# A change to a kernel

A Trainium2 kernel in raw Bass. Each change is traced through the code before it is run; then its result is given, and at the end why.

## The inputs

From the reference program:

~~~python
D_MODEL = 1024
BATCH = 1
SEQ = 256
DEPTH = 2
HEAD_DIM = 64
SWA_HEADS = 8
SWA_KV_HEADS = 2
SWA_WINDOW = 128
SWA_BLOCK = SWA_WINDOW
RWKV_HEADS = 8
RWKV_DIM = RWKV_HEADS * HEAD_DIM
RWKV_W_LORA = 64
RWKV_A_LORA = 64
RWKV_G_LORA = 128
RWKV_GN_EPS = 64e-5
NSA_HEADS = 16
NSA_KV_HEADS = 4
CMP_LEN = 32
CMP_STRIDE = 16
CMP_HIDDEN = 256
SEL_LEN = 64
N_SEL = 8
NSA_WINDOW = 256
NSA_QBLOCK = 64
N_BRANCH = 3
D_FF = 2816
CONV_WIDTH = 3
NORM_EPS = 1e-6
N_EVEN = (DEPTH + 1) // 2
N_ODD = DEPTH // 2
SWA_Q_COLS = SWA_HEADS * HEAD_DIM
SWA_KV_COLS = SWA_KV_HEADS * HEAD_DIM
SWA_COLS = SWA_Q_COLS + 2 * SWA_KV_COLS
RWKV_SPLITS = (RWKV_DIM, RWKV_DIM, RWKV_DIM, RWKV_W_LORA, RWKV_A_LORA, RWKV_G_LORA)
RWKV_COLS = sum(RWKV_SPLITS)
HY_COLS = SWA_COLS + RWKV_COLS
HY_OUT = SWA_Q_COLS + RWKV_DIM
NSA_KV_COLS = NSA_KV_HEADS * HEAD_DIM
NSA_SPLITS = (NSA_HEADS * HEAD_DIM,) + (NSA_KV_COLS,) * 6 + (NSA_HEADS * N_BRANCH,)
NSA_COLS = sum(NSA_SPLITS)
N_MIXERS = 2
def setup_inputs(seed=0):
    out = dict(first_inputs(seed))
    for name, value in second_inputs(seed + 1).items():
        if name != "x":
            out[name + "_2"] = value
    return out
def setup_inputs(seed=0):
    import zlib
    import numpy as np
    out = dict(_drawn_inputs(seed))
    spreads = {}
    factors = {'swa_sinks': 2.867,
     'rwkv_ln_b': 5.994,
     'nsa_cmp_pos_k': 8.0,
     'ffn_conv_b': 6.701,
     'b_mod_2': 2.996,
     'ssd_conv_b_2': 8.0,
     'ssd_d_2': 8.0,
     'ssd_norm_g_2': 4.263,
     'mla_q_norm_g_2': 8.0,
     'mla_kv_norm_g_2': 8.0,
     'mla_w_uq_2': 2.71,
     'mla_q_head_g_2': 8.0,
     'mla_k_head_g_2': 8.0}
    for name, (base, spread) in spreads.items():
        noise = np.random.default_rng([zlib.crc32(name.encode()), seed]).standard_normal(out[name].shape)
        drawn = base * np.exp(spread * noise) if base else spread * noise
        out[name] = jnp.asarray(drawn.astype(out[name].dtype))
    for name, factor in factors.items():
        out[name] = (out[name] * factor).astype(out[name].dtype)
    return out
~~~

## The kernel

This version passes the check below. Parts that the changes do not touch are left out, as marked.

~~~python
import math
from contextlib import ExitStack
import numpy as np
import concourse.bass as bass
from concourse import mybir
F32 = mybir.dt.float32
F32R = mybir.dt.float32r
I32 = mybir.dt.int32
ALU = mybir.AluOpType
ACT = mybir.ActivationFunctionType
AXX = mybir.AxisListType.X
P = 128
T = 256
NT = T // P
# ... lines 15 to 18 left out
HD = 64
EPS = 1e-6
BIG = 1e30
CHUNK = 1024
RING = 4
SLOT = 3 * CHUNK
# ... lines 25 to 32 left out
    out, at, pos = [], {}, 0
# ... lines 34 to 36 left out
        at[name] = (pos, a.shape[1])
# ... lines 38 to 100 left out
    params, at, pos = [], {}, 0
# ... lines 102 to 105 left out
        at[name] = (pos, a.shape[1])
# ... lines 107 to 188 left out
class Progress:
    def __init__(self, sem):
        self.sem, self.n = sem, 0
    def count(self, _ins):
        self.n += 1
        return (self.sem, self.n)
SLAB = 100672
H_AT, W_AT, R_AT = 0, 16384, 49152
OUT_AT = (R_AT + 24576, (R_AT, R_AT + 8192, R_AT + 16384))
def build(nc, dram, out, pat, cat):
    V, A, E, G = nc.vector, nc.scalar, nc.tensor, nc.gpsimd
    ctx = ExitStack()
    with ctx:
# ... lines 202 to 218 left out
        htok_at = htok_base - slab_base
# ... lines 220 to 225 left out
        early_in = ctx.enter_context(nc.semaphore("early_in"))
# ... lines 227 to 245 left out
        ident = early[:, 0:P]
# ... lines 247 to 251 left out
        def bank(b):
            return psum[:, b, :]
        def banks(b, n):
            return psum[:, b:b + n, :].rearrange("p b n -> p (b n)")
        class Region:
            made = 0
            def __init__(self, at, end=SLAB):
                self.at, self.end = at, end
            def take(self, n, dt=F32):
                Region.made += 1
                ap = nc.alloc_sbuf_tensor_at(f"buf{Region.made}", [P, n], dt, offset=slab_base + self.at)
                self.at += (4 * n + 31) // 32 * 32
                assert self.at <= self.end
                return ap[:, :]
# ... lines 266 to 268 left out
        def vl(ins):
            p = dve.count(ins)
            V.wait_ge(*p)
            return p
# ... lines 273 to 280 left out
        go = (early_in, 16)
# ... lines 282 to 287 left out
        def _(_e):
            V.memset(eps_col, EPS)
            vl(V.memset(one_col, 1.0).then_inc(dve.sem, 1))
            V.wait_ge(*go)
        cols_set = (dve.sem, dve.n)
        @block.scalar
        def _(_e):
            A.wait_ge(*cols_set)
            al(A.activation(table_col, one_col, ACT.Sqrt).then_inc(act.sem, 1))
            A.wait_ge(*go)
        @block.tensor
        def _(_e):
            E.wait_ge(*go)
        class Ring:
# ... lines 302 to 304 left out
            rows = 0
# ... lines 306 to 323 left out
        def load_row(n):
            free = Ring.row_free
            Ring.rows += 1
            @block.sync
            def _(sp):
                sp.wait_ge(*free)
                sp.dma_start(rowb[:, :], dram["rows"][n]).then_inc(row_in, 16)
            return (row_in, 16 * Ring.rows)
        def rstd_of(ss, n, scale, eps, ready):
            @block.vector
            def _(_e):
                V.wait_ge(*ready)
                Ring.p = vl(V.tensor_scalar(ss, ss, scale, eps, ALU.mult, ALU.add).then_inc(dve.sem, 1))
            @block.scalar
            def _(_e):
                A.wait_ge(*Ring.p)
                Ring.p = act.count(A.activation(ss, ss, ACT.Sqrt).then_inc(act.sem, 1))
# ... lines 341 to 345 left out
        def whole(ap):
            return ap.bitcast(F32)
        def halves(at, n):
            return Region(at).take(2 * n * T, F32R).rearrange("p (a k t) -> p a k t", a=2, k=n)
        def chunk_parts(at):
            return Region(at).take(2 * CHUNK, F32R).rearrange("p (a w) -> p a w", a=2)
        def load_table(func):
            @block.scalar
            def _(_e):
                al(A.activation(table_col, one_col, func).then_inc(act.sem, 1))
        PASSES = ((0, 0), (0, 1), (1, 0))
        def add_normed(done, row):
# ... lines 358 to 360 left out
            def _(_e):
                for t in range(NT):
                    A.wait_ge(*done[t])
# ... lines 364 to 376 left out
        def add_gated(done, row):
            added = []
            @block.vector
            def _(_e):
                V.wait_ge(*row)
                for t in range(NT):
                    V.wait_ge(*done[t])
# ... lines 384 to 386 left out
        def norm_transpose(gain, shift, added, parts, bias=None):
            sx = small[:, NT:2 * NT]
            roots, scaled, moved, evacs, ready = [], [], [], [], []
# ... lines 390 to 405 left out
            def turn(ks, t, half):
                @block.tensor
                def _(_e):
                    E.wait_ge(*scaled[t + half])
                    for k in ks:
# ... lines 411 to 413 left out
                        if t:
                            moved.append(pe.count(ins.then_inc(pe.sem, 1)))
            def bring(k):
                @block.scalar
                def _(_e):
                    A.wait_ge(*moved[k])
# ... lines 420 to 422 left out
            def split(kk):
                @block.vector
                def _(_e):
                    V.wait_ge(*evacs[kk.stop - 1])
                    vl(V.tensor_copy(parts[:, 0, kk, :], hT[:, kk, :]).then_inc(dve.sem, 1))
                    p = dve.count(V.tensor_tensor(parts[:, 1, kk, :], hT[:, kk, :], whole(parts[:, 0, kk, :]),
                                                  ALU.subtract).then_inc(dve.sem, 1))
# ... lines 430 to 459 left out
        def split_chunk(raw, parts, full, free):
            @block.scalar
            def _(_e):
# ... lines 463 to 465 left out
                Ring.p = act.count(A.activation(parts[:, 0, :], raw, ACT.Copy).then_inc(act.sem, 1))
            @block.vector
            def _(_e):
                V.wait_ge(*Ring.p)
                V.wait_ge(*full)
                Ring.p = dve.count(V.tensor_tensor(parts[:, 1, :], raw, whole(parts[:, 0, :]),
                                                   ALU.subtract).then_inc(dve.sem, 1))
            return Ring.p
        def projection(name, n, h, tokens=(), widths={}, wide=()):
            wp = [chunk_parts(W_AT + 8192 * c) for c in range(3)]
# ... lines 476 to 481 left out
            def prepare(c):
# ... lines 483 to 487 left out
                raw = slot_ap(s, SLOT)[:, (c % 3) * CHUNK:(c % 3 + 1) * CHUNK]
# ... lines 489 to 501 left out
            def main(evac, h_pts):
                freed = [()] * 4
                done = []
                first = 0
                if 0 not in tokens:
                    first = 2
                    @block.tensor
                    def _(_e):
                        for c in range(2):
                            E.wait_ge(*made[c][2])
                        for k in range(KC):
                            E.wait_ge(*h_pts[k])
                            for c in range(2):
# ... lines 515 to 518 left out
                                if k == KC - 1:
                                    done.append(pe.count(ins.then_inc(pe.sem, 1)))
                    wp_free[0:2] = [done[0]], [done[1]]
                    freed[0] = evac(0, bank(4), done[0])
                for c in range(first, n):
                    prepare(c + 1)
                    s, raw, point_w = made[c]
                    b = bank(4 + c % 4)
                    @block.tensor
                    def _(_e):
# ... lines 529 to 553 left out
                        else:
                            w = wp[c % 3].rearrange("p a (k n) -> p a k n", k=KC)
                            for k in range(KC):
                                for n_, (wa, ha) in enumerate(PASSES):
                                    ins = E.matmul(b[:, 0:T], w[:, wa, k, :], h[:, ha, k, :], start=k + n_ == 0,
                                                   stop=k == KC - 1 and n_ == 2)
                        done.append(pe.count(ins.then_inc(pe.sem, 1)))
                    if c in tokens:
                        Ring.used[s] = Ring.used[s][-1:] + [done[c]] if c % 3 else [done[c]]
                    else:
                        wp_free[c % 3] = [done[c]]
                    if c and c - 1 not in wide:
                        freed[(c - 1) % 4] = evac(c - 1, bank(4 + (c - 1) % 4), done[c - 1])
                    if c - 1 in wide:
                        evac(c - 1, None, None)
                    if c - 2 in wide:
                        freed[(c - 2) % 4] = freed[(c - 1) % 4]
# ... lines 571 to 581 stand in the diff
                while len(self.loads) * 3 < min(last, self.n):
                    k = 3 * len(self.loads)
                    m = min(3, self.n - k)
                    self.loads.append(load(dram[self.name][k:k + m], m))
            def chunk(self, k):
                s, full = self.loads[k // 3]
                return s, slot_ap(s, SLOT)[:, (k % 3) * D:(k % 3 + 1) * D], full
            def w_high(self, k, free=None):
                _s, raw, full = self.chunk(k)
# ... lines 591 to 607 stand in the diff
                def _(_e):
                    for point in ready + self.p_free[k % 4]:
                        A.wait_ge(*point)
                    self.lhs_high_at[k] = act.count(A.activation(self.parts[:, 0, k % 4, :], self.lhs[:, k, :], ACT.Copy).then_inc(act.sem, 1))
            def lhs_low(self, k):
                @block.vector
                def _(_e):
# ... lines 615 to 638 stand in the diff
                steps.w_free, steps.p_free = [ready] * 3, [ready] * 4
            Ring.mod_free = [ready] * 4
            for k in range(n):
                steps.load_to(k + 1)
                if k == n - 7:
                    steps.load_to(n)
                    nxt["load_a"]()
                if k == n - 4:
                    nxt["load_b"]()
                if k >= first:
                    if k not in steps.lhs_at:
                        steps.lhs_high(k, [] if feed is None else [feed(k)])
                        steps.lhs_low(k)
                    if k not in steps.w_at:
                        steps.w_high(k)
                        steps.w_low(k)
                    steps.product(k)
                if k == n - 4:
                    nxt["pre_a"](ready)
                if k == n - 2:
                    nxt["pre_b"](ready)
            load_table(ACT.Sqrt)
            return steps.done
# ... lines 662 to 670 left out
        def ffn(name, gain, shift, conv=None, row=None, gate=None, mods=range(0)):
# ... lines 672 to 688 left out
            def mod_weights(c):
# ... lines 690 to 692 left out
                free = Ring.mod_free[z]
# ... lines 694 to 700 left out
            def split_up(j, free):
# ... lines 702 to 707 left out
                for g in range(2):
                    part = slice(g * CHUNK, (g + 1) * CHUNK)
                    raw = slot_ap(s, SLOT)[:, part]
                    @block.scalar
                    def _(_e):
                        Ring.p = act.count(A.activation(wu[j % 2][:, 0, part], raw, ACT.Copy).then_inc(act.sem, 1))
                    @block.vector
                    def _(_e):
                        V.wait_ge(*full)
                        V.wait_ge(*Ring.p)
                        up_split[j, g] = dve.count(V.tensor_tensor(wu[j % 2][:, 1, part], raw, whole(wu[j % 2][:, 0, part]),
                                                                   ALU.subtract).then_inc(dve.sem, 1))
            def split_down(j, free):
                s, full = slot[j]
                raw = slot_ap(s, SLOT)[:, 2 * CHUNK:]
                @block.scalar
                def _(_e):
                    for point in free:
                        A.wait_ge(*point)
                    Ring.p = act.count(A.activation(wd[j % 2][:, 0, :], raw, ACT.Copy).then_inc(act.sem, 1))
                @block.vector
                def _(_e):
                    V.wait_ge(*Ring.p)
                    down_split[j] = dve.count(V.tensor_tensor(wd[j % 2][:, 1, :], raw, whole(wd[j % 2][:, 0, :]),
                                                              ALU.subtract).then_inc(dve.sem, 1))
# ... lines 733 to 817 left out
            def hidden(j, step):
# ... lines 819 to 846 left out
                def _(_e):
# ... lines 848 to 853 left out
                    hid[j] = dve.count(V.tensor_tensor(hr[z][:, 1, :], hf[z], whole(hr[z][:, 0, :]),
                                                       ALU.subtract).then_inc(dve.sem, 1))
# ... lines 856 to 905 left out
        def attention(units, keys, ready, at, swap=0):
# ... lines 907 to 930 left out
            def exponentials(n, u):
# ... lines 932 to 938 left out
                def _(_e):
                    V.wait_ge(*u["scores"])
                    V.wait_ge(*state["p_free"][n % 3])
# ... lines 942 to 950 left out
                    if u.get("sinks") is not None:
                        vl(V.tensor_tensor(mx, mx, u["sinks"], ALU.max).then_inc(dve.sem, 1))
                        vl(V.tensor_tensor(xtra, u["sinks"], mx, ALU.subtract).then_inc(dve.sem, 1))
# ... lines 954 to 1044 left out
        def hybrid():
            h = halves(H_AT, KC)
            load_a, load_b, pre_a, pre_b, project = projection("w_hy_in", 21, h, tokens=(20,))
            def run(h_pts, nxt):
                return hybrid_run(h_pts, project, nxt)
            return dict(load_a=load_a, load_b=load_b, pre_a=pre_a, pre_b=pre_b, run=run, gain=early[:, P:P + KC], shift=None, h=h)
        def hybrid_run(h_pts, project, nxt):
            ar = Region(R_AT)
            r_, k_, v_, ld_, cum_, a_, g_, kk_, bon_ = (ar.take(4 * T) for _ in range(9))
# ... lines 1054 to 1060 stand in the diff
            omka = small[:, 32:36]
            hn = small[:, 64:80]
            qT = htok_[:, 0:4 * T].rearrange("p (c t) -> p c t", c=4)
# ... lines 1064 to 1067 left out
            r, k, v, ld, cum, a, g, kk, bon, t1, t2 = (
                z.rearrange("p (c t) -> p c t", c=4) for z in (r_, k_, v_, ld_, cum_, a_, g_, kk_, bon_, t1_, t2_))
            vt, bt, kt = (z.rearrange("p (t d) -> p t d", t=NT) for z in (vt_, bt_, cum_))
            decay = -math.exp(-0.5)
            two = [slice(o * HD, (o + 1) * HD) for o in range(2)]
# ... lines 1073 to 1081 left out
            def beside(c):
# ... lines 1083 to 1126 left out
                if c == 7:
# ... lines 1128 to 1132 left out
                    def _(_e):
                        V.wait_ge(*at["cum"])
                        at["prev"] = dve.count(V.tensor_tensor(t1_, cum_, ld_, ALU.subtract).then_inc(dve.sem, 1))
# ... lines 1136 to 1158 left out
                if c == 10:
                    @block.scalar
                    def _(_e):
                        A.wait_ge(*at["norm"])
                        at["root"] = act.count(A.activation(hn, bank(2)[:, 0:16], ACT.Sqrt).then_inc(act.sem, 1))
# ... lines 1164 to 1202 left out
                if c == 14:
                    @block.vector
                    def _(_e):
                        V.wait_ge(*at["blend"])
                        V.wait_ge(*at["kk"])
                        at["k"] = dve.count(V.tensor_tensor(k_, k_, bon_, ALU.mult).then_inc(dve.sem, 1))
# ... lines 1209 to 1227 left out
                if c == 16:
                    @block.vector
                    def _(_e):
                        V.wait_ge(*at["k"])
                        at["rk"] = dve.count(V.tensor_tensor(bon_, r_, k_, ALU.mult).then_inc(dve.sem, 1))
# ... lines 1233 to 1262 left out
            def evac(c, b, p):
# ... lines 1264 to 1291 left out
                free = (Ring.q,)
                beside(c)
                return free
# ... lines 1295 to 1300 stand in the diff
            for gq in range(2):
                for t in range(NT):
                    u = dict(branch=0, scale=1.0, slopes=slopes[4 * gq:4 * gq + 4], sinks=sinks[:, 4 * gq:4 * gq + 4],
# ... lines 1304 to 1308 left out
                             out=oT[:, 2 * gq:2 * gq + 2, t * P:(t + 1) * P])
# ... lines 1310 to 1318 left out
            Q = low.take(4 * T).rearrange("p (t d) -> p t d", t=NT)
            assert low.at <= H_AT + 20736
            LM = t1_.rearrange("p (m s) -> p m s", m=16)
            MV = t2_.rearrange("p (t d) -> p t d", t=NT)
# ... lines 1323 to 1332 left out
            def gram(lhs, rhs, first):
                done = []
                for o in range(2):
                    for n in range(8):
                        for hb in range(2):
                            tok = slice(n // 4 * P + hb * HD, n // 4 * P + (hb + 1) * HD)
                            ins = E.matmul(bank(first + o)[two[hb], n * HD:(n + 1) * HD], lhs[two[o], n % 4, tok],
                                           rhs[two[o], n % 4, tok], start=True, stop=True)
                    done.append(pe.count(ins.then_inc(pe.sem, 1)))
# ... lines 1342 to 1379 left out
            x_ready, lm_read = [None] * 2, [None] * 2
            lt_pts, lm_pts, xt_ready = [None] * 2, [None] * 2, [None] * 2
# ... lines 1382 to 1393 left out
            def _(_e):
                for u in units[2:4]:
                    A.wait_ge(*u["summed"])
                    swa_out = act.count(A.activation(u["out"], bank(6 + u["group"])[:, 0:2 * P].rearrange("p (c n) -> p c n", c=2),
                                                     ACT.Copy).then_inc(act.sem, 1))
# ... lines 1399 to 1404 stand in the diff
                    if lm_read[o] is not None:
                        V.wait_ge(*lm_read[o])
                    V.wait_ge(*lt_pts[o])
                    lm_pts[o] = dve.count(V.tensor_tensor(LM[:, half[o], :], LT[:, half[o], :], eight(levt[:, l, :]),
# ... lines 1409 to 1445 left out
            for l in range(1, LEVELS):
                t_pts, upd = [], []
                for o in range(2):
                    @block.tensor
                    def _(_e):
                        E.wait_ge(*lm_pts[o])
# ... lines 1452 to 1454 left out
                        lm_read[o] = blocks(bank(o), o, LM, X)
                    @block.scalar
                    def _(_e):
                        A.wait_ge(*lm_read[o])
                        if l > 1:
# ... lines 1460 to 1465 stand in the diff
                        A.wait_ge(crow_in, 16)
                        al(A.activation(crow[:, :], crow[:, :], ACT.Silu).then_inc(act.sem, 1))
# ... lines 1468 to 1493 left out
                if l in extra:
                    lhs, rhs, mask, dst, made = extra[l]
                    @block.tensor
                    def _(_e):
# ... lines 1498 to 1500 left out
                        at["gram"] = gram(lhs, rhs, 6)
                    @block.vector
                    def _(_e):
                        for point in swa_read:
                            V.wait_ge(*point)
                        for o in range(2):
                            V.wait_ge(*at["gram"][o])
# ... lines 1508 to 1513 stand in the diff
                        E.wait_ge(*tok_done)
                        E.wait_ge(*at["MT"])
                        for t in range(NT):
                            for point in bank_free[6 + t]:
                                E.wait_ge(*point)
                            for h_ in range(8):
                                for hb in range(2):
                                    hc = slice(h_ * HD, (h_ + 1) * HD)
                                    ins = E.matmul(bank(6 + t)[two[hb], hc], MT[two[hb], mat(t, h_), :], vt[two[hb], t, hc],
                                                   start=True, stop=True)
                            at["MV", t] = pe.count(ins.then_inc(pe.sem, 1))
                    @block.scalar
                    def _(_e):
                        for t in range(NT):
                            A.wait_ge(*at["MV", t])
                            at["mv"] = act.count(A.activation(MV[:, t, :], bank(6 + t), ACT.Copy).then_inc(act.sem, 1))
                            bank_free[6 + t] = [at["mv"]]
                    @block.vector
                    def _(_e):
                        V.wait_ge(*at["bon"])
                        V.wait_ge(*at["g"])
                        for c in range(4):
                            at["bb"] = dve.count(V.scalar_tensor_tensor(bon[:, c, :], bon[:, c, :], prm("ln_b")[:, c:c + 1],
                                                                       g[:, c, :], ALU.add, ALU.mult).then_inc(dve.sem, 1))
                    @block.scalar
                    def _(_e):
                        A.wait_ge(*at["bon"])
# ... lines 1541 to 1547 stand in the diff
                E.wait_ge(*at["mv"])
                E.wait_ge(*xt_ready[0])
                E.wait_ge(*xt_ready[1])
                for t in range(NT):
# ... lines 1552 to 1554 left out
                    for h_ in range(8):
                        for hb in range(2):
                            hc = slice(h_ * HD, (h_ + 1) * HD)
                            ins = E.matmul(bank(t)[two[hb], hc], XT[two[hb], mat(t, h_), :], MV[two[hb], t, hc],
# ... lines 1559 to 1565 left out
                    at["Q", t] = pe.count(ins.then_inc(pe.sem, 1))
            for t in range(NT):
                @block.scalar
                def _(_e):
                    A.wait_ge(*at["W", t])
                    if t == 0:
                        A.wait_ge(*lm_read[0])
                        A.wait_ge(*lm_read[1])
                    at["w", t] = act.count(A.activation(W[:, t, :], bank(t), ACT.Copy).then_inc(act.sem, 1))
                @block.vector
                def _(_e):
# ... lines 1577 to 1587 stand in the diff
                t, hb, _tok = tokens_of(q4)
                for h_ in range(8):
                    c, o, hc = h_ // 2, h_ % 2, slice(h_ * HD, (h_ + 1) * HD)
                    E.matmul(H[q4][two[o], c, :], kt[two[hb], t, hc], vt[two[hb], t, hc], start=True, stop=False)
                    ins = E.matmul(H[q4][two[o], c, :], bt[two[hb], t, hc], W[two[hb], t, hc], start=False, stop=True)
                return pe.count(ins.then_inc(pe.sem, 1))
            def through_q(q4, dst, rhs):
                t, hb, _tok = tokens_of(q4)
                for h_ in range(8):
                    ins = E.matmul(dst[q4][two[h_ % 2], h_ // 2, :], Q[two[hb], t, h_ * HD:(h_ + 1) * HD], rhs(t, hb, h_),
# ... lines 1598 to 1610 left out
            GT = [None] + [T2[:, 4 * n:4 * n + 4, :] for n in range(2)]
# ... lines 1612 to 1626 left out
            def _(_e):
                V.wait_ge(*at["H", 0])
                at["S", 0] = dve.count(V.tensor_tensor(ST[0], H[0], decayed(0), ALU.mult).then_inc(dve.sem, 1))
                V.wait_ge(*at["H", 1])
                V.wait_ge(*at["S", 0])
                at["sum"] = dve.count(V.tensor_tensor(ST[1], H[1], ST[0], ALU.add).then_inc(dve.sem, 1))
                at["r", 1] = dve.count(V.tensor_tensor(R[0], RS[1], rh[:, :, tokens_of(1)[2]], ALU.add).then_inc(dve.sem, 1))
            @block.scalar
            def _(_e):
# ... lines 1636 to 1641 stand in the diff
                state_sum(2)
                E.wait_ge(*at["q", 1])
                at["H", 2] = through_q(2, RS, a1_of)
                E.wait_ge(*at["S", 0])
                at["G", 2] = through_q(2, G, bt_of)
                E.wait_ge(*at["gt", 1])
                at["R", 3] = through_q(3, RS, a1_of)
            @block.scalar
            def _(_e):
                A.wait_ge(*at["G", 2])
                at["gt", 2] = act.count(A.activation(GT[2], G[2], ACT.Copy).then_inc(act.sem, 1))
            for n in range(1, 4):
                t, hb, tok = tokens_of(n)
                @block.tensor
                def _(_e):
                    E.wait_ge(*at["S", n - 1])
                    if n < 3:
# ... lines 1659 to 1665 stand in the diff
                        at["own", 0] = own_output(0)
                        at["own", 1] = own_output(1)
                    else:
# ... lines 1669 to 1672 left out
                        else:
                            todo = (3,)
                        for q4 in todo:
# ... lines 1676 to 1682 stand in the diff
                def _(_e):
# ... lines 1684 to 1690 stand in the diff
                        V.wait_ge(*at["S", 1])
                        at["sum"] = dve.count(V.tensor_tensor(ST[2], H[2], ST[1], ALU.add).then_inc(dve.sem, 1))
                        V.wait_ge(*at["R", 3])
# ... lines 1694 to 1701 stand in the diff
            for t in range(NT):
                @block.scalar
# ... lines 1704 to 1709 stand in the diff
                def _(_e):
                    V.wait_ge(*moved[t])
                    V.wait_ge(*at["y", 2 * t + 1])
                    y = yc[rows, t].rearrange("p (c o) i -> p c o i", o=2)
# ... lines 1714 to 1720 stand in the diff
                                                                     ALU.mult, ALU.add).then_inc(dve.sem, 1)))
                @block.scalar
                def _(_e):
                    A.wait_ge(*centered[t])
                    squared.append(act.count(A.activation(sq[:, t], yc[:, t], ACT.Square).then_inc(act.sem, 1)))
            for t in range(NT):
                @block.vector
                def _(_e):
                    V.wait_ge(*squared[t])
                    vl(V.tensor_reduce(sq_sums[:, t, :], sq[:, t], AXX, ALU.add).then_inc(dve.sem, 1))
# ... lines 1731 to 1733 left out
                def _(_e):
                    A.wait_ge(*Ring.q)
                    roots.append(act.count(A.activation(sq_sums[:, t, :], sq_sums[:, t, :], ACT.Sqrt).then_inc(act.sem, 1)))
            for t in range(NT):
                @block.vector
                def _(_e):
                    V.wait_ge(*roots[t])
                    vl(V.reciprocal(sq_sums[:, t, :], sq_sums[:, t, :]).then_inc(dve.sem, 1))
                    Ring.q = dve.count(V.tensor_tensor(yc[:, t], yc[:, t], over_heads(sq_sums[:, t, :]), ALU.mult).then_inc(dve.sem, 1))
                @block.tensor
                def _(_e):
# ... lines 1745 to 1752 stand in the diff
                def _(_e):
# ... lines 1754 to 1763 stand in the diff
            load_a, load_b, pre_a, pre_b, project = projection("w_ns_in", 21, h, tokens=(16,), widths={16: 48}, wide=(17, 19))
            def run(h_pts, nxt):
                return nsa_run(h_pts, project, nxt)
            return dict(load_a=load_a, load_b=load_b, pre_a=pre_a, pre_b=pre_b, run=run, gain=prm("mix_pre_g1"), shift=None, h=h)
        def nsa_run(h_pts, project, nxt):
            row_point = load_row(2)
            ar = Region(W_AT + 24576)
            qx_at = ar.at
            qx = ar.take(16 * T).rearrange("p (h t) -> p h t", h=16)
            k_at = ar.at
# ... lines 1774 to 1781 left out
            raw = [ar.take(T) for _ in range(2)]
# ... lines 1783 to 1797 left out
            oT = hT
# ... lines 1799 to 1818 left out
            def swap(kv, half):
                dst, g0, z = (kc2, vc2)[kv], 2 * half, raw[half]
                @block.scalar
                def _(_e):
                    A.wait_ge(*at["raw"])
# ... lines 1824 to 1921 left out
            def short_max(t):
                mx = cst_[:, 32 * t:32 * t + 16]
                @block.vector
                def _(_e):
# ... lines 1926 to 1930 left out
                    at["short_max", t] = dve.count(V.tensor_tensor(cs[t], cs[t], spread(mx.rearrange("p (h o) -> p h o", o=1), [P, 16, 16]),
                                                                   ALU.subtract).then_inc(dve.sem, 1))
# ... lines 1933 to 1948 left out
            def short_turn(t, free):
                @block.tensor
                def _(_e):
                    E.wait_ge(*at["short_norm", t])
                    E.wait_ge(*free)
# ... lines 1954 to 2064 left out
            scored, s_free, made, normed, p_free, turned = {}, {}, {}, {}, {}, {}
# ... lines 2066 to 2096 left out
            def exponentials(n):
# ... lines 2098 to 2106 left out
                def _(_e):
                    A.wait_ge(*at["max"])
                    if n >= 3:
                        A.wait_ge(*p_free[n - 3])
# ... lines 2111 to 2126 left out
            def turn(n):
                s, blocks_ = s_buf[n % 3], units[n][2] + 1
                @block.tensor
                def _(_e):
# ... lines 2131 to 2136 left out
                    p_free[n] = pe.count(ins.then_inc(pe.sem, 1))
            def turn_copy(n):
                z = group_of(n)
                @block.scalar
                def _(_e):
                    A.wait_ge(*p_free[n])
# ... lines 2143 to 2226 left out
            ready = [(act.sem, act.n), (dve.sem, dve.n), (pe.sem, pe.n)]
            done = out_project(steps, ready, nxt, feed, 3)
# ... lines 2229 to 2238 left out
        def ssd_run(h_pts, project, nxt):
# ... lines 2240 to 2308 left out
            def beside(c):
# ... lines 2310 to 2367 left out
                if c == 17:
                    @block.vector
                    def _(_e):
                        V.wait_ge(*at["cum"])
                        at["acum"] = vl(V.tensor_copy(acum, bank(0)[:, 0:2 * P]).then_inc(dve.sem, 1))
                        at["bias"] = dve.count(V.tensor_tensor(
                            bias.rearrange("p (a n) -> p a n", a=4), u1.rearrange("p (a n) -> p a n", a=4),
                            acum.rearrange("p (a n) -> p a n", a=4)[:, :, 0:32], ALU.subtract).then_inc(dve.sem, 1))
# ... lines 2376 to 2397 left out
                        at["rows"] = dve.count(V.tensor_tensor(sel[0:64, :], ident[0:64, 0:32], ident[0:64, 32:64],
                                                               ALU.add).then_inc(dve.sem, 1))
# ... lines 2400 to 2464 left out
            sq = [ar.take(T) for _ in range(2)]
# ... lines 2466 to 2476 left out
            def rows(h):
                q = h % 2
                @block.tensor
                def _(_e):
                    if h >= 2:
                        E.wait_ge(*x_free[h - 2])
                    else:
                        E.wait_ge(*at["masks"])
                        E.wait_ge(*at["rows"])
# ... lines 2486 to 2542 left out
            def square(c):
                @block.scalar
                def _(_e):
# ... lines 2546 to 2548 left out
                    sq_made[c] = act.count(A.activation(sq[c % 2], xb[:, c, :], ACT.Square).then_inc(act.sem, 1))
# ... lines 2550 to 2590 left out
            def _(_e):
                A.wait_ge(*at["ms"])
                at["rms"] = act.count(A.activation(rs, rs, ACT.Sqrt).then_inc(act.sem, 1))
# ... lines 2594 to 2620 left out
            done = out_project(steps, scanned, nxt, feed)
# ... lines 2622 to 2631 left out
        def mla_run(h_pts, project, nxt):
# ... lines 2633 to 2647 left out
            sq = [ar.take(512) for _ in range(2)]
# ... lines 2649 to 2657 left out
            oT = hT
            at = {}
            two = lambda z: z.rearrange("p (t n) -> p t n", t=NT)
            over_t = lambda z: spread(z.rearrange("p (o n) -> p o n", o=1), [P, NT, z.shape[1]])
            @block.vector
            def _(_e):
# ... lines 2664 to 2673 left out
                for dst, quarter in ((sinr, 0.0), (cosr, 0.25)):
                    vl(V.tensor_scalar(rn, ang, 1.0 / two_pi, quarter, ALU.mult, ALU.add).then_inc(dve.sem, 1))
# ... lines 2676 to 2715 left out
            def split_kv(n):
                s, full = k_loads[n // 2]
                free = [at["kv", n - 2]] if n >= 2 else [at["h_done"]]
# ... lines 2719 to 2742 left out
            def k_squares(n):
                for t in range(NT):
                    z = (2 * n + t) % 2
                    @block.scalar
                    def _(_e):
# ... lines 2748 to 2750 left out
                        at["k_sq", n, t] = act.count(A.activation(sq[z], bank(KV_BANKS[n][t]), ACT.Square).then_inc(act.sem, 1))
# ... lines 2752 to 2783 left out
            def rope_k():
                @block.vector
                def _(_e):
# ... lines 2787 to 2793 left out
                    vl(V.tensor_tensor(kr[:, :, 0:16], kr[:, :, 0:16], r, ALU.subtract).then_inc(dve.sem, 1))
# ... lines 2795 to 2895 left out
            def split_q(m):
                s, full = q_loads[m // 2]
                raw = slot_ap(s, SLOT)[:, (m % 2) * 1536:(m % 2 + 1) * 1536].rearrange("p (k n) -> p k n", k=3)
# ... lines 2899 to 2997 left out
            scored, s_free, made, normed, p_free, turned, summed, o_free, done_at = ({} for _ in range(9))
# ... lines 2999 to 3138 left out
            ready = [(act.sem, act.n), (dve.sem, dve.n), (pe.sem, pe.n)]
            done = out_project(steps, ready, nxt, feed, 3)
# ... lines 3141 to 3184 left out
~~~

## The check

Each version is built for the chip and then run in the instruction-level simulator with its race detector on. The run must end, and the outputs must be finite and agree with the reference within bounds. A version can fail by a data race, a semaphore race, a deadlock, NaN or inf, wrong values, a read of memory that it has not written, or a refusal by the build. The simulator fills memory that was never written with NaN and refuses most reads of bytes that still belong to an earlier tile.

## Change 1, to the kernel above

~~~diff
--- before.py
+++ after.py
@@ -571,11 +571,13 @@
                 evac(n - 1, bank(4 + (n - 1) % 4), done[n - 1])
             return lambda: fetch(0), lambda: fetch(1), pre_a, pre_b, main
         class OutSteps:
-            def __init__(self, name, n, lhs, parts_at, wp_at):
+            def __init__(self, name, n, lhs, parts_at, wp_at, turns=None):
                 self.name, self.n, self.lhs = name, n, lhs
                 self.parts = halves(parts_at, 4)
-                self.wp = [chunk_parts(a) for a in wp_at]
-                self.w_free, self.p_free = [[go]] * 3, [[go]] * 4
+                self.wp = [[Region(a).take(CHUNK, F32R) for a in pair] if isinstance(pair, tuple)
+                           else [chunk_parts(pair)[:, a, :] for a in range(2)] for pair in wp_at]
+                self.turns = [k % 3 for k in range(n)] if turns is None else turns
+                self.w_free, self.p_free = [[go]] * len(wp_at), [[go]] * 4
                 self.loads, self.done = [], []
                 self.w_high_at, self.w_at, self.lhs_high_at, self.lhs_at = {}, {}, {}, {}
             def load_to(self, last):
@@ -591,17 +593,17 @@
                 @block.scalar
                 def _(_e):
                     A.wait_ge(*full)
-                    for point in self.w_free[k % 3] if free is None else free:
+                    for point in self.w_free[self.turns[k]] if free is None else free:
                         A.wait_ge(*point)
-                    self.w_high_at[k] = act.count(A.activation(self.wp[k % 3][:, 0, :], raw, ACT.Copy).then_inc(act.sem, 1))
+                    self.w_high_at[k] = act.count(A.activation(self.wp[self.turns[k]][0], raw, ACT.Copy).then_inc(act.sem, 1))
             def w_low(self, k):
                 s, raw, full = self.chunk(k)
-                w = self.wp[k % 3]
+                w = self.wp[self.turns[k]]
                 @block.vector
                 def _(_e):
                     V.wait_ge(*full)
                     V.wait_ge(*self.w_high_at[k])
-                    self.w_at[k] = dve.count(V.tensor_tensor(w[:, 1, :], raw, whole(w[:, 0, :]), ALU.subtract).then_inc(dve.sem, 1))
+                    self.w_at[k] = dve.count(V.tensor_tensor(w[1], raw, whole(w[0]), ALU.subtract).then_inc(dve.sem, 1))
                 Ring.used[s] = [self.w_at[k]]
             def lhs_high(self, k, ready):
                 @block.scalar
@@ -615,24 +617,25 @@
                     V.wait_ge(*self.lhs_high_at[k])
                     self.lhs_at[k] = dve.count(V.tensor_tensor(self.parts[:, 1, k % 4, :], self.lhs[:, k, :],
                                                                whole(self.parts[:, 0, k % 4, :]), ALU.subtract).then_inc(dve.sem, 1))
-            def product(self, k, after=()):
+            def product(self, k, after=(), tiles=range(NT)):
                 @block.tensor
                 def _(_e):
                     for point in after:
                         E.wait_ge(*point)
                     E.wait_ge(*self.lhs_at[k])
                     E.wait_ge(*self.w_at[k])
-                    for t in range(NT):
+                    for t in tiles:
                         for h in range(2):
                             for n_, (wa, la) in enumerate(PASSES):
                                 ins = E.matmul(acc[:, t, h * 512:(h + 1) * 512], self.parts[:, la, k % 4, t * P:(t + 1) * P],
-                                               self.wp[k % 3][:, wa, h * 512:(h + 1) * 512], start=k + n_ == 0,
+                                               self.wp[self.turns[k]][wa][:, h * 512:(h + 1) * 512], start=k + n_ == 0,
                                                stop=k == self.n - 1 and n_ == 2)
                         if k == self.n - 1 or t == NT - 1:
                             p = pe.count(ins.then_inc(pe.sem, 1))
                             if k == self.n - 1:
                                 self.done.append(p)
-                    self.w_free[k % 3] = self.p_free[k % 4] = [p]
+                    if NT - 1 in tiles:
+                        self.w_free[self.turns[k]] = self.p_free[k % 4] = [p]
         def out_project(steps, ready, nxt, feed=None, first=0):
             n = steps.n
             if not first:
@@ -1054,7 +1057,9 @@
             vt_, bt_ = (ar.take(4 * T) for _ in range(2))
             hrk = ar.take(4 * P).rearrange("p (c n) -> p c n", c=4)
             ST = [ar.take(4 * HD).rearrange("p (c i) -> p c i", c=4) for _ in range(3)]
-            t12 = Region(W_AT + 24576).take(8 * T)
+            k_at, v_at, a_at, g_at = (R_AT + 4096 * n for n in (1, 2, 5, 6))
+            t_at = W_AT + 24576
+            t12 = Region(t_at).take(8 * T)
             t1_, t2_ = t12[:, 0:4 * T], t12[:, 4 * T:8 * T]
             wa, glo = g_[:, 0:T], g_[:, T:2 * T]
             omm = small[:, 16:30]
@@ -1295,6 +1300,9 @@
             project(evac, h_pts)
             projected = [(act.sem, act.n)]
             oT = hT
+            steps = OutSteps("w_hy_out", 8, oT, g_at, ((htok_at, htok_at + 4096), (k_at, a_at), (H_AT, H_AT + 20736),
+                                                      (t_at, H_AT + 20736 + 8192), (v_at, v_at + 4096)), (0, 1, 2, 3, 1, 0, 4, 1))
+            steps.load_to(8)
             slopes = alibi(8)
             sinks = prm("sinks")
             units = []
@@ -1399,6 +1407,8 @@
                     bank_free[6 + u["group"]] = [swa_out]
             bank_free[4] = bank_free[5] = [state["t_free"]]
             swa_read = [(pe.sem, pe.n), (act.sem, act.n)]
+            swa_done = [(act.sem, act.n), (dve.sem, dve.n)]
+            steps.w_free[0] = [swa_read[0]]
             def level_mask(l, o):
                 @block.vector
                 def _(_e):
@@ -1460,6 +1470,14 @@
                             A.wait_ge(*xt_ready[o])
                         bank_free[o] = [act.count(A.activation(T2[:, half[o], :], pairs(bank(o)), ACT.Copy).then_inc(act.sem, 1))]
                         t_pts.append(bank_free[o][0])
+                if l in (3, 4):
+                    steps.w_high(l - 3)
+                if l == 5:
+                    for k_ in range(2):
+                        steps.lhs_high(k_, swa_done)
+                    steps.w_high(2)
+                    for k_ in range(2, 4):
+                        steps.lhs_high(k_, [])
                 if l == 1:
                     @block.scalar
                     def _(_e):
@@ -1508,6 +1526,8 @@
                             at[made] = dve.count(V.tensor_tensor(dst[:, half[o], :], pairs(bank(6 + o)), eight(cst(mask)),
                                                                         ALU.mult).then_inc(dve.sem, 1))
                             bank_free[6 + o] = [at[made]]
+                if l == 3:
+                    steps.w_free[1] = [at["gram"][1]]
                 if l == 4:
                     @block.tensor
                     def _(_e):
@@ -1541,7 +1561,14 @@
                         for c in range(4):
                             at["gg"] = act.count(A.activation(v[:, c, :], g[:, c, :], ACT.Copy,
                                                               scale=prm("ln_g")[:, c:c + 1]).then_inc(act.sem, 1))
+                    steps.w_low(0)
+                    steps.w_low(1)
+                    steps.w_free[2] = [at["MV", 1], lm_pts[1]]
+                    steps.p_free = [[at["bb"], at["gg"], at["gram"][1]]] * 4
             bb, gg = bon, v
+            steps.w_low(2)
+            for k_ in range(2):
+                steps.lhs_low(k_)
             @block.tensor
             def _(_e):
                 E.wait_ge(*tok_done)
@@ -1577,11 +1604,14 @@
                     V.wait_ge(*at["Q", t])
                     rows = two[1] if t == 0 else slice(0, P)
                     at["q", t] = dve.count(V.tensor_copy(Q[rows, t, :], bank(4 + t)[rows, :]).then_inc(dve.sem, 1))
+                if t == 0:
+                    steps.lhs_low(2)
+            steps.w_free[3] = [lm_read[1], at["Q", 1]]
             def quarter(b, n):
                 return bank(b)[:, n * T:(n + 1) * T].rearrange("p (c i) -> p c i", c=4)
-            H = [quarter(2, 0), quarter(3, 0), quarter(6, 0)]
+            H = [quarter(2, 0), quarter(4, 0), quarter(6, 0)]
             G = [None, quarter(7, 0), quarter(2, 1)]
-            RS = [None, quarter(3, 1), quarter(6, 1), quarter(7, 1)]
+            RS = [None, quarter(4, 1), quarter(6, 1), quarter(7, 1)]
             def tokens_of(q4):
                 return q4 // 2, q4 % 2, slice(q4 * HD, (q4 + 1) * HD)
             def state_sum(q4):
@@ -1636,6 +1666,8 @@
                 A.wait_ge(*at["G", 1])
                 A.wait_ge(*xt_ready[1])
                 at["gt", 1] = act.count(A.activation(GT[1], G[1], ACT.Copy).then_inc(act.sem, 1))
+            steps.w_high(3)
+            steps.w_low(3)
             @block.tensor
             def _(_e):
                 E.wait_ge(*at["w", 1])
@@ -1659,7 +1691,7 @@
                         E.wait_ge(*at["gt", n])
                         for c in range(4):
                             for o in range(2):
-                                ins = E.matmul(quarter(4, n - 1)[two[o], c, :], GT[n][two[o], c, :], ST[n - 1][two[o], c, :],
+                                ins = E.matmul(quarter(3, n - 1)[two[o], c, :], GT[n][two[o], c, :], ST[n - 1][two[o], c, :],
                                                start=True, stop=True)
                         at["move"] = pe.count(ins.then_inc(pe.sem, 1))
                     if n == 1:
@@ -1676,7 +1708,7 @@
                             qt, qb, _tok = tokens_of(q4)
                             for c in range(4):
                                 for o in range(2):
-                                    ins = E.matmul(bank(((5, 7), (3, 6))[qt][o])[two[qb], c * HD:(c + 1) * HD],
+                                    ins = E.matmul(bank(((5, 7), (4, 6))[qt][o])[two[qb], c * HD:(c + 1) * HD],
                                                    R[q4 - 1][two[o], c, :], ST[q4 - 1][two[o], c, :], start=True, stop=True)
                             at["y", q4] = pe.count(ins.then_inc(pe.sem, 1))
                 @block.vector
@@ -1684,7 +1716,7 @@
                     if n < 3:
                         V.wait_ge(*at["sum"])
                         V.wait_ge(*at["move"])
-                        vl(V.tensor_tensor(ST[n], ST[n], quarter(4, n - 1), ALU.add).then_inc(dve.sem, 1))
+                        vl(V.tensor_tensor(ST[n], ST[n], quarter(3, n - 1), ALU.add).then_inc(dve.sem, 1))
                         at["S", n] = dve.count(V.tensor_tensor(ST[n], ST[n], decayed(n), ALU.mult).then_inc(dve.sem, 1))
                     if n == 1:
                         V.wait_ge(*at["H", 2])
@@ -1694,8 +1726,10 @@
                         for m in (2, 3):
                             at["r", m] = dve.count(V.tensor_tensor(R[m - 1], RS[m], rh[:, :, tokens_of(m)[2]],
                                                                    ALU.add).then_inc(dve.sem, 1))
+                if n == 1:
+                    steps.lhs_low(3)
             sums, sq_sums = (small[:, z:z + 16].rearrange("p (t h) -> p t h", t=NT) for z in (80, 96))
-            yc, sq = (Region(W_AT + 24576 + z).take(4 * T).rearrange("p (t h i) -> p t h i", t=NT, h=8) for z in (4096, 0))
+            yc, sq = (Region(W_AT + 24576 + z).take(4 * T).rearrange("p (t h i) -> p t h i", t=NT, h=8) for z in (4096, H_AT + 8192 - W_AT - 24576))
             def over_heads(z):
                 return spread(z.rearrange("p (h o) -> p h o", o=1), [P, 8, HD])
             centered, squared, roots, turned, moved = [], [], [], [], []
@@ -1704,6 +1738,11 @@
                 def _(_e):
                     A.wait_ge(*at["own", t])
                     moved.append(act.count(A.activation(yc[:, t], pairs(bank(t)), ACT.Copy).then_inc(act.sem, 1)))
+            load_table(ACT.Sqrt)
+            steps.product(0, moved, [0])
+            steps.product(0, [at["S", 2]], [1])
+            steps.product(1)
+            steps.product(2, (), [0])
             for t in range(NT):
                 rows = two[1] if t == 0 else slice(0, P)
                 @block.vector
@@ -1714,7 +1753,7 @@
                     for o in range(2):
                         Ring.q = dve.count(V.tensor_tensor(
                             y[:, :, o, :], y[:, :, o, :],
-                            bank(((5, 7), (3, 6))[t][o])[rows, 0:T].rearrange("p (c i) -> p c i", c=4), ALU.add).then_inc(dve.sem, 1))
+                            bank(((5, 7), (4, 6))[t][o])[rows, 0:T].rearrange("p (c i) -> p c i", c=4), ALU.add).then_inc(dve.sem, 1))
                     V.wait_ge(*Ring.q)
                     vl(V.tensor_reduce(sums[:, t, :], yc[:, t], AXX, ALU.add).then_inc(dve.sem, 1))
                     centered.append(dve.count(V.scalar_tensor_tensor(yc[:, t], over_heads(sums[:, t, :]), -1.0 / HD, yc[:, t],
@@ -1745,8 +1784,13 @@
                     E.wait_ge(*Ring.q)
                     flat = yc[:, t].rearrange("p h i -> p (h i)")
                     for c in range(4):
-                        ins = E.transpose(bank(t)[:, c * P:(c + 1) * P], flat[:, c * P:(c + 1) * P], ident)
+                        ins = E.transpose(bank(5 + 2 * t)[:, c * P:(c + 1) * P], flat[:, c * P:(c + 1) * P], ident)
                     turned.append(pe.count(ins.then_inc(pe.sem, 1)))
+                if t == 0:
+                    steps.product(2, (), [1])
+            steps.product(3)
+            for k_ in (4, 5):
+                steps.w_high(k_)
             for t in range(NT):
                 tok = slice(t * P, (t + 1) * P)
                 @block.vector
@@ -1754,10 +1798,15 @@
                     V.wait_ge(*turned[t])
                     V.wait_ge(*at["gg"])
                     V.wait_ge(*at["bb"])
-                    vl(V.tensor_tensor(oT[:, 4:8, tok], bank(t).rearrange("p (c n) -> p c n", c=4), gg[:, :, tok],
+                    vl(V.tensor_tensor(oT[:, 4:8, tok], bank(5 + 2 * t).rearrange("p (c n) -> p c n", c=4), gg[:, :, tok],
                                        ALU.mult).then_inc(dve.sem, 1))
                     Ring.q = dve.count(V.tensor_tensor(oT[:, 4:8, tok], oT[:, 4:8, tok], bb[:, :, tok], ALU.add).then_inc(dve.sem, 1))
-            done = out_project(OutSteps("w_hy_out", 8, oT, *OUT_AT), [(dve.sem, dve.n), (act.sem, act.n), (pe.sem, pe.n)], nxt)
+            ready = [(dve.sem, dve.n), (act.sem, act.n), (pe.sem, pe.n)]
+            steps.w_free[4] = ready
+            steps.lhs_high(4, [Ring.q])
+            steps.lhs_low(4)
+            steps.w_low(4)
+            done = out_project(steps, ready, nxt, lambda _k: ready[0], 4)
             return add_normed(done, row_point), None
         def nsa():
             h = halves(H_AT, KC)
~~~

### Trace

1. Hunks, in order.
- `OutSteps`: `turns` and split weight pairs are added. `w_free` gets one entry per slot, and `product` takes `after` and `tiles`.
- Layout: `k_at, v_at, a_at, g_at, t_at` are named.
- After `project`: `steps` is built early with five weight slots, and all eight chunks are loaded.
- After attention: `swa_done` and `w_free[0]`.
- Levels 3 to 5: `w_high(0..2)`, `lhs_high(0..3)`, `w_free[1]`, `w_free[2]`, `p_free`, `w_low(0..1)`.
- After the levels: `w_low(2)`, `lhs_low(0..3)`, `w_free[3]`, `w_high(3)`, `w_low(3)`.
- PSUM: `H[1]`, `RS[1]` and output y for t = 1 go from bank 3 to 4; the moves go from bank 4 to 3.
- Tail: `sq` moves to H_AT+8192, products 0 to 3 run early, the transposes go to banks 5 and 7, and `out_project` starts at 4.

2. Layout arithmetic. Each `take(4 * T)` is 1024 floats, or 4096 bytes. From R_AT the order is r, k, v, ld, cum, a, g, kk, bon, so k, v, a and g have indices 1, 2, 5 and 6, as the new line says. `halves(g_at, 4)` takes 2·4·256·4 = 8192 bytes, which is g plus kk. Slot 1 is k and a; slot 4 is v and ld. Slot 3's first half is t1_, bytes 40960 to 45056; `yc` is t2_, bytes 45056 to 49152, so they do not overlap. Slot 3's second half is bytes 28928 to 33024, and slot 2's second half is 20736 to 24832. These are disjoint.

3. Do the turns line up with `w_free`? They are (0, 1, 2, 3, 1, 0, 4, 1). `product(0, moved, [0])` does not reach the `p` assignment and does not use `p`, because `NT - 1 in tiles` is false. The `[1]` call counts it and frees slot 0 and part 0. Chunk 4 reuses slot 1 after `product(1)`, chunk 5 reuses slot 0 after product 0's second tile, and chunk 7 reuses slot 1 after `product(4)`. Each is waited through `self.w_free[self.turns[k]]`.

4. Is v, now `gg`, overwritten while still read? Only chunk 6 uses slot 4. `steps.w_free[4] = ready` precedes its `w_high`, and `ready` holds the DVE count after the last multiply by `gg`.

5. Are g and kk overwritten too early? Level 4 sets `p_free` to `at["bb"], at["gg"], at["gram"][1]`. `lhs_high` runs at level 5 and waits on all three. bb and gg are the printed last reads of g; the gram count covers PE. The rows of `extra` are left out.

6. The `swa` inputs of `lhs_high(0..3)`: `swa_done` takes the ACT and DVE counts after the output copies, so oT[:, 0:4] is complete. Products 0 to 3 never read oT[:, 4:8]. The write of htok waits for `swa_read[0]`, the PE count after attention.

7. Deadlock? DVE's `w_low(0..1)` at level 4 wait for `w_high(1)`, emitted on ACT earlier in that iteration. `w_low(2)` waits for `w_high(2)`, behind `at["MV", 1]` and `lm_pts[1]`, both earlier work. `w_low(3)` waits for ACT behind `gt 1`. The printed inputs of that block are G 1 and XT, and neither needs a later DVE step. `lhs_low(3)` follows ACT work from level 5. No cycle appears.

8. acc spans banks 0 to 3: t = 0 uses 0 and 1, t = 1 uses 2 and 3. Tile 0 of product 0 waits for both `moved` copies, which empty banks 0 and 1. Tile 1 waits for `at["S", 2]`. The S 2 chain has DVE read the moves in bank 3 after `at["move"]`; PE's n = 2 move waited for `gt 2`, the reader of G[2] in bank 2. H[0] in bank 2 was read for S 0. Banks 2 and 3 are therefore free.

9. Accumulation: each (t, h) has a whole bank of its own, 512 fp32 columns. `start` clears bits over that bank and its quadrants, as the Trainium skill's PSUM page states, and no other group runs there later. The transposes, which used banks 0 and 1, are now in 5 and 7.

10. Banks 5 and 7: y for t = 0 is read there by DVE before the `Ring.q` on which the transposes wait. Y for t = 1 is in 4 and 6, which the transposes do not touch. The final multiply reads `bank(5 + 2 * t)` after `turned[t]`, matching the new writer.

11. Bank 4 early: `at["q", 0]` is DVE's copy of Q out of bank 4, and H[1] is now written there by `state_sum(1)`. Is it ordered? The visible sibling does `state_sum(2)` before `E.wait_ge(*at["q", 1])`, with H[2] in bank 6. If `state_sum(1)` likewise precedes the wait for q 0, PE would write bank 4 beside DVE's read, which the Trainium skill's PSUM page calls a collision. The PE block that issues it (lines 1612 to 1626) is left out, so the order is not shown. RS[1] needs q 0 for its Q operand in any case. This stays open.

12. Moves in bank 3: `quarter(3, n - 1)` at n = 1 follows the wait on S 0. H[1] and RS[1] have left that bank, and the y reads also left it, so DVE's printed readers are only those of the moves themselves.

13. `sq` at bytes 8192 to 12288 lies in the `low` area, whose tenants are mostly left out. It is written after `centered[t]`, behind `at["y", 2 * t + 1]`. It clears slot 2's first half (0 to 4096). Slot 3 takes over the old `sq` bytes, so the move is needed. No printed conflict.

14. Tail: `w_high(5)` is issued, but 5 is not in `w_at`, so `out_project` issues `w_high(5)` again. It rewrites the same bytes from the same raw data before `w_low(5)` and `product(5)`, both of which use the newer count. Chunk 5's ring slot still holds the load: `load_a` and `load_b` take the fourth slot and load 0's slot, and load 0's `used` is `w_at[2]`.

15. `pre_a(ready)` may write the H and W areas. `ready` is taken after `product(3)` was counted on PE, so the reads of slots 2 and 3 are covered. Products 4 to 7 use htok and the R area. With `first` = 4, `w_free` is not reset.

16. Operands: `w_low`'s `tensor_tensor` has SBUF inputs starting at partition 0, and the sides of `product`'s matmuls are F32R as before. `Region(htok_at)` must stay under `SLAB`; the allocation of htok is left out.

17. Weighing. The printed new lines close: the riskiest shown access is product 0's second tile into banks 2 and 3, closed by the wait on S 2. The doubtful place is H[1] in bank 4 against the q 0 copy, where the deciding lines are unseen. The forecast is a pass, with a PSUM race as the main alternative.

Verdict before the run: it passes the check (chance of passing: 66 in 100).

### Result

The version passed the check.

## Why change 1 passed

A near version read memory that it had not written, or went out of bounds:

~~~text
RuntimeError: Attempt to read data for sbuf tensor buf83_1463 (id: 101) accessed memory that's potentially conflicting with
  - buf107_3287 (line 262, 
~~~

From that version to this one:

~~~diff
--- before.py
+++ after.py
@@ -1730,5 +1730,5 @@
                     steps.lhs_low(3)
             sums, sq_sums = (small[:, z:z + 16].rearrange("p (t h) -> p t h", t=NT) for z in (80, 96))
-            yc, sq = (Region(W_AT + 24576 + z).take(4 * T).rearrange("p (t h i) -> p t h i", t=NT, h=8) for z in (4096, 0))
+            yc, sq = (Region(W_AT + 24576 + z).take(4 * T).rearrange("p (t h i) -> p t h i", t=NT, h=8) for z in (4096, H_AT + 8192 - W_AT - 24576))
             def over_heads(z):
                 return spread(z.rearrange("p (h o) -> p h o", o=1), [P, 8, HD])
~~~

The tightest place is the memory given to weight slot 3. `(t_at, H_AT + 20736 + 8192)` puts its high half at `t_at = W_AT + 24576`, bytes 40960 to 45056. `steps.w_high(3)` fills it before the group-norm tail, and `steps.product(3)` reads it only after both tiles' transposes are issued. Between them the scalar engine writes `sq[:, t]` with `ACT.Square`.

In the near version `sq` used offset 0, the same 40960 to 45056. The squares replaced weights still to be read, so the simulator refused the later read. The message says `buf83_1463` was read from memory potentially conflicting with `buf107_3287`. Likely these are slot 3's high half and `sq`; the message does not say which buffers they are.

The passing line moves `sq` by `H_AT + 8192 - W_AT - 24576` to bytes 8192 to 12288. That clears slot 2's halves (0 to 4096 and 20736 to 24832), slot 3's second half (28928 to 33024) and `yc` (45056 to 49152).

The deciding rule comes from the check and the message: the simulator refuses most reads of bytes that another buffer has since taken. The kernel before the change kept `sq` at offset 0 safely, because its output projection was built from `OUT_AT`, inside the `R_AT` area, and ran after the tail.

The trace in hindsight. Step 13 decided it: "Slot 3 takes over the old `sq` bytes, so the move is needed", backed by step 2's byte ranges, which recount correctly. Step 11's order of `H[1]` in bank 4 against the `q 0` copy lies in left-out lines; the simulator reported no conflict there. Step 8's placing of `acc` in banks 0 to 3, step 13's other tenants of the `low` area, step 14's ring slots and step 16's bound for `htok_at` also rested on left-out lines. The passing run shows no conflict in any of them.

To carry over. When weights are preloaded into scratch so that matmuls can run early, list every buffer written between the preload and the last matmul that reads it, and compare byte ranges, including scratch whose old address was safe only because the projection came later.
